# A change to a kernel

A Trainium2 kernel in raw Bass. Each change is traced through the code before it is run; then its result is given, and at the end why.

## The inputs

From the reference program:

~~~python
D_MODEL = 1024
BATCH = 1
SEQ = 512
DEPTH = 1
N_Q_HEADS = 8
N_KV_HEADS = 2
HEAD_DIM = 64
Q_GROUP = N_Q_HEADS // N_KV_HEADS
ATT_WIDTH = N_Q_HEADS * HEAD_DIM
KV_WIDTH = N_KV_HEADS * HEAD_DIM
WINDOW = 128
ATT_BLOCK = 128
SGU_WIDTH = D_MODEL // 2
SGU_GROUPS = 8
SGU_GROUP_DIM = SGU_WIDTH // SGU_GROUPS
SGU_CHUNK = 128
N_BRANCHES = 2
IN_WIDTH = ATT_WIDTH + 2 * KV_WIDTH + 2 * SGU_WIDTH + N_BRANCHES * D_MODEL
D_FF = 256 * ((8 * D_MODEL // 3 + 255) // 256)
CONV_WIDTH = 3
NORM_EPS = 1e-6
NEG_INF = -1e30
N_META = 16
GRID_W = 64
EPS = 1e-6
MLA_HEADS = 8
MLA_NOPE = 128
MLA_ROPE = 64
MLA_V = 128
MLA_Q_RANK = 256
MLA_KV_RANK = 256
MLA_WIDTH = MLA_HEADS * MLA_V
ROPE_BASE = 10000.0
Q_BLOCK = 128
NA_HEADS = 16
NA_HEAD_DIM = 64
NA_WIDTH = NA_HEADS * NA_HEAD_DIM
NA_WIN_R = 8
NA_WIN_C = 16
D_INNER = MLA_WIDTH + NA_WIDTH
IN_SIZES = (MLA_Q_RANK, MLA_KV_RANK, MLA_ROPE, MLA_WIDTH, NA_WIDTH, NA_WIDTH, NA_WIDTH, NA_WIDTH)
D_IN_PROJ = sum(IN_SIZES)
def setup_inputs(seed=0):
    out = dict(first_inputs(seed))
    for name, value in second_inputs(seed + 1).items():
        if name != "x":
            out[name + "_2"] = value
    return out
def setup_inputs(seed=0):
    import zlib
    import numpy as np
    out = dict(_drawn_inputs(seed))
    spreads = {}
    factors = {'q_norm': 7.686,
     'k_norm': 8.0,
     'sinks': 22.154,
     'sgu_norm': 4.438,
     'conv_b': 4.075,
     'meta_tokens_2': 3.235,
     'norm_w_2': 8.0,
     'q_lat_norm_w_2': 8.0,
     'kv_lat_norm_w_2': 8.0,
     'mla_qn_w_2': 8.0,
     'mla_qpe_w_2': 8.0,
     'mla_kn_w_2': 8.0,
     'mla_kpe_w_2': 8.0,
     'na_q_norm_w_2': 8.0,
     'na_k_norm_w_2': 8.0,
     'na_meta_bias_2': 7.627}
    for name, (base, spread) in spreads.items():
        noise = np.random.default_rng([zlib.crc32(name.encode()), seed]).standard_normal(out[name].shape)
        drawn = base * np.exp(spread * noise) if base else spread * noise
        out[name] = jnp.asarray(drawn.astype(out[name].dtype))
    for name, factor in factors.items():
        out[name] = (out[name] * factor).astype(out[name].dtype)
    return out
~~~

## The kernel

This version passes the check below. Parts that the changes do not touch are left out, as marked.

~~~python
from contextlib import ExitStack
import numpy as np
import concourse.bass as bass
from concourse import mybir
ACT = mybir.ActivationFunctionType
ALU = mybir.AluOpType
AX = mybir.AxisListType
F32 = mybir.dt.float32
F32R = mybir.dt.float32r
P = 128
D = 1024
KT = D // P
S = 512
META = 16
# ... lines 15 to 17 left out
ATT_H, KV_H, HD = 8, 2, 64
# ... lines 19 to 34 left out
N_MLA = N_LAT + 5
N_OM = N_MLA + 16
N_NA = N_OM + 8
# ... lines 38 to 46 left out
END = META + HALF_TILE
NA_W = [END + META + P, META + 2 * P, META + 2 * P, P + END]
NA_K = [0, END, END + META + P, END + META + 2 * P]
NA_KEYS = 2 * END + META + 3 * P
NA_OFF = [0, END + META + P, END + 2 * META + P, END + 3 * META + 3 * P]
NA_COLS = 2 * END + 3 * META + 4 * P
NA_FULL = [1, 2, 2, 1]
NA_WIN = [END + META, META, 0, 0]
NA_META = [0, 0, 2 * P, P]
NA_ENDS = [END, META, META, END]
NA_SLOT = [0, 0, 0, 1]
# ... lines 58 to 66 stand in the diff
            q_lat_norm_w_2, kv_lat_norm_w_2, w_uq_2, w_ukv_2, mla_qn_w_2, mla_qpe_w_2, mla_kn_w_2,
            mla_kpe_w_2, na_q_norm_w_2, na_k_norm_w_2, na_meta_bias_2, w_out_2, rel_bias,
            c_ident, c_blocks, c_rot, c_cos, c_sin, c_dist, c_slope, c_mask, out):
    with ExitStack() as ctx:
        def sb(name, shape, dt=F32, at=ctx):
            return at.enter_context(nc.sbuf_tensor(name, shape, dt))
# ... lines 73 to 135 left out
        with ExitStack() as three:
# ... lines 137 to 172 left out
            with ExitStack() as a:
# ... lines 174 to 179 left out
                nk_high = sb("nk_high", [P, NA_KEYS], F32R, a)
                nk_low = sb("nk_low", [P, NA_KEYS], F32R, a)
                nq_high = sb("nq_high", [P, S], F32R, a)
                nq_low = sb("nq_low", [P, S], F32R, a)
# ... lines 184 to 187 left out
                ne = sb("ne", [P, 2, 2, META + 2 * P], F32, a)
# ... lines 189 to 197 left out
        ps = ctx.enter_context(nc.psum_tensor("ps", [P, 8, 512], F32))
# ... lines 199 to 202 left out
        def half_tiles(ap, first, n):
# ... lines 204 to 206 left out
            return bass.AP(tensor=ap.tensor, offset=ap.offset + first, ap=[list(d) for d in ap.ap[:-1]] + dims)
# ... lines 208 to 218 left out
        strip_used = sem("strip_used")
        def strip_sources(n, i):
            def cols(w, c, k0=0, kn=KT):
                v = w[0].rearrange("(k p) c -> p k c", p=P)
                h = (kn + 1) // 2
                return [(slice(0, P), (a, b), P, v[:, k0 + a:k0 + b, bass.ds(c, P)])
# ... lines 225 to 227 left out
            if n < N_GATE:
# ... lines 229 to 232 left out
                return [("c", g * HD, HD, v[:, :, g * 256 + (m - 2) * HD:g * 256 + (m - 1) * HD])
# ... lines 234 to 236 left out
            if n < N_OUT:
                m = n - N_MERGE
                c = i * P + ((m - m % 4) * P + (m % 4) // 2 * 256)
                if m % 2 == 1:
                    v = w_oa[0].rearrange("(g j d) c -> g d j c", g=2, d=HD)
                    return [(slice(g * HD, g * HD + HD), (0, 4), 256, v[g][:, :, bass.ds(c, 256)])
                            for g in range(2)]
                v = w_ob[0].rearrange("(k p) c -> p k c", p=P)
                return [(slice(0, P), (a, a + 2), 256, v[:, a:a + 2, bass.ds(c, 256)]) for a in (0, 2)]
# ... lines 246 to 260 left out
            if n < N_OM:
                g, gate = divmod(n - N_MLA, 2)
                if gate:
# ... lines 264 to 268 left out
            if n < N_NA:
                m = cols(w_out_2, (n - N_OM + i) * P)
                if (n - N_OM) % 2 == 0:
                    v = w_out_2[0].rearrange("(k p) c -> p k c", p=P)
                    m = m[:1] + [(slice(0, P), (a, b), P, v[:, a:b, bass.ds((n - N_OM + i) * P, P)])
                                 for a, b in ((4, 7), (7, 8))]
                return m
            if n < N_ON:
                m = n - N_NA
                pair, s = (m - m % 4) // 4, m % 4
                c = (2624, 1600, 3648, 4672)[s]
                return cols(w_in_2, i * (P // 4) + pair * P + c)
# ... lines 281 to 283 left out
            return [(slice(0, P), (k, k + 1), 512, v[:, k:k + 1, :]) for k in range(2)]
        def load_strip(sp, n, i=0):
# ... lines 286 to 288 left out
            for load in strip_sources(n, i):
# ... lines 290 to 292 left out
                elif load[0] == "h":
                    _, c, row, src = load
                    dst = slot.rearrange("p (b k c) -> p b k c", b=2, k=2)[:, c // 512, :, 0:row]
                elif load[0] == "twice":
# ... lines 297 to 307 left out
        def make_high(dve, n, i=0):
            if isinstance(i, int) and n + i >= N_END:
                return
            dve.wait_ge(landed[n % RAW], i * 16 + 32 * (n // RAW + 1))
            if N_MLA <= n < N_NA and (n - N_MLA) % 2 == 0:
                dve.wait_ge(s["twice_in"], i * 8 + 16 * ((n - N_MLA) // 2 + 1))
            if n >= RING:
                dve.wait_ge(strip_used, i + (n - RING + 1))
            dve.tensor_copy(w_high[:, n % RING, :], w_raw[:, n % RAW, :]).then_inc(high_made, 1)
# ... lines 317 to 320 left out
        def split_here(dve, n):
            make_high(dve, n)
# ... lines 323 to 326 left out
        def product(pe, acc, n, col, step, tiles, moving, first=True, last=True, ks=None, width=P, ready=None):
            for k in range(*(ks or (0, tiles))):
# ... lines 329 to 333 left out
                pe.matmul(acc, wh, mh, start=first and k == 0, stop=False)
# ... lines 335 to 337 left out
        def product_two(pe, banks, n, high, low, done, ks=(0, KT), used=None, moving=None):
            for k in range(*ks):
                mh, ml = (moving or hx)(k)
                at = slice(k * P, (k + 1) * P)
# ... lines 342 to 353 left out
        def product_wide(pe, bank, n, col, step, tiles, high, low, ks=None):
            for k in range(*(ks or (0, tiles))):
                c = col + k * step
                wh, wl = w_high[:, n % RING, c:c + P], w_low[:, n % RING, c:c + P]
                for wt, mt, one_, end in ((wh, high, k == 0, False), (wh, low, False, False),
                                          (wl, high, False, k == tiles - 1)):
                    for h in range(2):
                        done = pe.matmul(ps[:, bank + h, 0:HALF], wt, mt[:, k, h * HALF:h * HALF + HALF],
                                         start=one_, stop=end)
# ... lines 363 to 367 left out
        names = """consts_in more_in ident_in x_in x_rest_in meta_in ones_set in_turned x_ready cols_ready gain_ready
# ... lines 369 to 383 left out
            q_sq q_sq_low q_kept q_sum q_root q_normed n_high n_low nv_kept nv_turned nv_ready g_part g_done
            t_scored t_masked t_neg t_exp t_inv t_probs t_turned t_copied_a t_copied_b t_summed t_y
            t_high t_low
# ... lines 387 to 389 left out
        ends = {
# ... lines 391 to 400 left out
            "na": [("t_low", 9)],
# ... lines 402 to 426 left out
        def norm_square(act, t, k, src, n=S):
            if k >= 2 and t >= 2:
                act.wait_ge(s["norm_added"], 6 * (t - 2) + max(k - 2, 1))
            elif k >= 2:
# ... lines 431 to 460 left out
        def _(sp):
# ... lines 462 to 488 left out
            for n0, n1, step in ((N_GATE, N_MERGE, 4), (N_MERGE, N_OUT, 4), (N_OUT, N_UP, 4), (N_UP, N_DOWN, 4)):
                with sp.Fori(0, (n1 - n0) // step) as turn:
                    i = turn * step
# ... lines 492 to 505 left out
            for n0, n1 in ((N_MLA, N_OM), (N_OM, N_NA)):
                with sp.Fori(0, (n1 - n0) // 4) as turn:
                    i = turn * 4
# ... lines 509 to 536 left out
            for half in range(2):
                for t in range(4):
                    if half == 0:
                        sp.wait_ge(s["out_left"], t + 1)
                    elif t % 2:
# ... lines 542 to 544 left out
                    d = slice(half * 512, half * 512 + 512)
# ... lines 546 to 552 left out
        def _(pool):
# ... lines 554 to 576 left out
            for n0, n1 in ((N_GATE, N_MERGE), (N_MERGE, N_OUT)):
                with pool.Fori(0, (n1 - n0) // 4) as turn:
                    i = turn * 4
# ... lines 580 to 587 left out
            with pool.Fori(0, 11) as turn:
                i = turn * 4
# ... lines 590 to 616 left out
            def head(i, c, more=True):
# ... lines 618 to 621 left out
                ahead = N_MLA + 2 * (c + 1) + 3
# ... lines 623 to 629 left out
                make_low(pool, ahead, i * 4)
                m_low(i, c + 1, 0)
                m_low(i, c + 1, 2)
                make_low(pool, ahead + 1, i * 4)
# ... lines 634 to 675 left out
            def low_of(i, c, m):
                pool.wait_ge(s["n_high"], i * 4 + (2 * c + m + 1))
                dst, src, hi = ((nk_low[:], nk_n[:], nk_high[:]), (nq_low[:], nq_f, nq_high[:]))[m]
                pool.tensor_tensor(dst, src, hi.bitcast(F32), ALU.subtract).then_inc(s["n_low"], 1)
            def y_parts(i, c):
                pool.wait_ge(s["t_high"], i * 2 + (c + 1))
                at = bass.ds(i * 2 + c, 1)
                pool.tensor_tensor(y_low[:, at, :], ny[:].rearrange("p (o q) -> p o q", o=1),
                                   y_high[:, at, :].bitcast(F32), ALU.subtract).then_inc(s["t_low"], 1)
            def pair(i, c, more=True):
                if more:
                    ahead = N_NA + 4 * (c + 2)
# ... lines 688 to 690 left out
                    make_low(pool, ahead, i * 8)
# ... lines 692 to 695 left out
                if more:
                    squares_low(i, c + 1, 1)
                    make_low(pool, ahead + 1, i * 8)
# ... lines 699 to 702 left out
                    make_low(pool, ahead + 2, i * 8)
                    make_low(pool, ahead + 3, i * 8)
# ... lines 705 to 722 left out
            pair(0, 0)
            with pool.Fori(0, 3) as i:
                pair(i, 1)
                pair(i, 2)
            pair(3, 1, more=False)
# ... lines 728 to 730 left out
        def _(pe):
# ... lines 732 to 816 left out
            def sv_turn(c):
                if c == 0:
                    pe.wait_ge(s["sv_normed"], 4)
                elif c == 1:
# ... lines 821 to 828 left out
            for m in range(6):
# ... lines 830 to 835 left out
                elif m == 2:
                    pe.wait_ge(s["ws_made"], 2)
                elif m == 4:
                    sv_turn(0)
                    sv_turn(1)
                elif m == 5:
                    sv_turn(2)
                    sv_turn(3)
                for part, ks in enumerate(cuts[m]):
# ... lines 845 to 849 left out
                    elif m >= 2 and part == 0:
# ... lines 851 to 868 left out
            def a_scores(j, t, first=False):
# ... lines 870 to 872 left out
                if not first:
                    pe.wait_ge(s["a_masked"], j * 8 + 2 * t)
                for h in range(2):
                    mm = pe.matmul(ps[:, h, 0:w], q_st[h * HD:(h + 1) * HD, t * P:(t + 1) * P],
                                   k_t[h * HD:(h + 1) * HD, (t + 1) * P - w:(t + 1) * P], start=True, stop=True)
# ... lines 878 to 887 left out
            def a_weigh(j, t):
# ... lines 889 to 892 left out
                for a, kt in enumerate(ks):
                    for h in range(2):
                        d = slice(h * HD, (h + 1) * HD)
# ... lines 896 to 898 left out
            def a_pair(j, more=True):
                for t in range(4):
# ... lines 901 to 903 left out
                    elif t:
# ... lines 905 to 910 left out
                    elif more:
# ... lines 912 to 917 left out
            a_scores(0, 0, first=True)
# ... lines 919 to 924 left out
            for u in range(4):
                if u >= 2:
                    pe.wait_ge(s["m_part"], 4 * (u - 1))
                for turn, b in enumerate((1, 0)):
                    n = N_MERGE + 2 * u + turn
                    pe.wait_ge(low_made, n + 1)
                    if u == 0 and turn == 1:
                        after(pe, "att")
                    for m in range(2):
                        mm = product(pe, ps[:, 4 * turn + 2 * (u % 2) + m, :], n, m * P, 2 * P, 4,
# ... lines 935 to 976 left out
            def kv_rows(m, k0, k1):
                pe.wait_ge(low_made, N_LAT + m + 1)
                for k in range(k0, k1):
# ... lines 980 to 983 left out
            def kpe_rows(k0, k1):
                if k0 == 0:
                    pe.wait_ge(low_made, N_LAT + 5)
                    pe.wait_ge(s["lat_root"], 3)
                mm = product_wide(pe, 0, N_LAT + 4, 0, P, KT, h_high, h_low, ks=(k0, k1))
# ... lines 989 to 1017 left out
            def m_scores(i, c, t, first=False):
                z_, q = c % 2, slice(t * P, (t + 1) * P)
# ... lines 1020 to 1022 left out
                if not first:
                    pe.wait_ge(s["s_exp"], i * 8 + (4 * c + t))
                for b in range(2):
                    k = slice(b * HALF, (b + 1) * HALF)
# ... lines 1027 to 1030 left out
                    if first and b == 0:
# ... lines 1032 to 1035 left out
            def m_turn(i, c, t):
# ... lines 1037 to 1043 left out
                elif t == 0:
# ... lines 1045 to 1048 left out
            def m_weigh(i, c, p):
                z_, q = c % 2, slice(p * 2 * P, (p + 1) * 2 * P)
# ... lines 1051 to 1061 left out
            def m_project(i, c, what):
# ... lines 1063 to 1071 left out
                elif what == 3:
# ... lines 1073 to 1077 left out
                else:
                    if what == 2:
                        pe.wait_ge(s["p_root"], i * 10 + (heads(c, 6, 4) + 2 * nth(c, 1) + 1))
                    elif c:
# ... lines 1082 to 1084 left out
            def m_sums(i, c, item):
# ... lines 1086 to 1094 left out
                elif item == 2:
# ... lines 1096 to 1176 left out
            def early(m, ks):
                if ks[0] == 0:
                    pe.wait_ge(low_made, N_OM + m + 1)
                product(pe, ps[:, OM_BANK[m], :], N_OM + m, 0, P, KT, yx, last=False, ks=ks)
            def last(m):
                pe.wait_ge(s["s_low"], 9)
                product(pe, ps[:, OM_BANK[m], :], N_OM + m, 0, P, KT, yx, first=False, ks=(7, 8)).then_inc(strip_used, 1)
            def last_head(i, c):
# ... lines 1185 to 1187 left out
                early(0, (0, 6))
# ... lines 1189 to 1192 left out
                early(1, (0, 5))
# ... lines 1194 to 1196 left out
                early(0, (6, 7))
                early(1, (5, 7))
                m_weigh(i, c, 0)
                pe.wait_ge(s["mv_low_"], 8)
                early(2, (0, 2))
                m_scores(i, c, 3)
                m_turn(i, c, 2)
                early(2, (2, 7))
                m_turn(i, c, 3)
                early(3, (0, 3))
                m_weigh(i, c, 1)
                early(3, (3, 5))
                last(0)
                early(3, (5, 7))
# ... lines 1211 to 1240 left out
            m_scores(0, 0, 0, first=True)
# ... lines 1242 to 1244 left out
                head_then_odd(i, 2)
            last_head(3, 1)
            after(pe, "mla")
            for m in range(4, 8):
                pe.wait_ge(low_made, N_OM + m + 1)
                if m == 7:
# ... lines 1251 to 1268 stand in the diff
                    pe.wait_ge(s["t_copied_a"], i * 8 + (4 * c + t))
                for a in range(NA_FULL[t]):
                    for h in range(2):
                        o = (2 * a + h) * P
                        k = NA_WIN[t] + a * P
                        pe.transpose(ps[:, 2, o:o + P], ne[:, t % 2, h, k:k + P], ident[:])
                if c or t:
                    pe.wait_ge(s["t_copied_b"], i * 8 + (4 * c + t))
                for h in range(2):
                    mm = pe.transpose(ps[0:NA_ENDS[t], 3, h * P:(1 + h) * P],
                                      ne[:, t % 2, h, NA_META[t]:NA_META[t] + NA_ENDS[t]], ident[:])
                mm.then_inc(s["t_turned"], 1)
            def weigh(i, c, p):
# ... lines 1282 to 1284 left out
                if p == 0:
                    pe.wait_ge(s["nv_ready"], i * 2 + (c + 1))
                if c or p:
                    pe.wait_ge(s["t_y"], i * 4 + (2 * c + p))
                for a, q in (((0, slice(0, 2 * P)), (1, slice(P, 2 * P))), ((1, slice(0, 2 * P)), (0, slice(0, P))))[p]:
                    for h in range(2):
                        d = slice(h * HD, (h + 1) * HD)
                        pe.matmul(ps[d, 4, q], nv[:, z_, a + p, d], np_[:, a, h, q], start=a == p, stop=False)
                for h in range(2):
                    d = slice(h * HD, (h + 1) * HD)
                    mm = pe.matmul(ps[d, 4, 0:2 * P], nv_end[:, z_, p, d], np_end[:, p, h, :], start=False, stop=True)
                mm.then_inc(s["t_summed"], 1)
            def project(i, c, m, half=None):
                n = N_NA + 4 * c + m
                if half != 1:
                    pe.wait_ge(low_made, i * 8 + (n + 1))
                cut = 6 if m == 3 and c == 0 else 4
                ks = {None: (0, 8), 0: (0, cut), 1: (cut, 8)}[half]
                if m in (0, 2):
                    mm = product_wide(pe, 5, n, 0, P, KT, h_high, h_low, ks)
                else:
                    mm = product(pe, ps[:, 4 if m == 3 and c == 0 else 7, :], n, 0, P, KT, hx, ks=ks)
                if half != 0:
                    mm.then_inc(strip_used, 1)
            def sums(i, c, m):
                pe.wait_ge(s["q_sq_low"], i * 4 + (2 * c + m + 1))
                pe.wait_ge(s["q_kept"], i * 4 + (2 * c + m + 1))
                for part in (sq_high, sq_low):
                    one_, end = part is sq_high, part is sq_low
                    if m:
                        mm = pe.matmul(ps[:, 7, :], blocks_r[:], part[:, 0:S], start=one_, stop=end)
                    else:
                        for h in range(2):
                            mm = pe.matmul(ps[:, 5 + h, 0:HALF], blocks_r[:], part[:, h * HALF:(h + 1) * HALF],
                                           start=one_, stop=end)
                mm.then_inc(s["q_sum"], 1)
            def turn_v(i, c):
                pe.wait_ge(s["nv_kept"], i * 2 + (c + 1))
                for a in range(3):
                    pe.transpose(ps[:, 5, a * P:(a + 1) * P], nvf[:, END + a * P:END + (a + 1) * P], ident[:])
                for e, of in enumerate((nvf[:, 0:END], nvf_end[:])):
                    mm = pe.transpose(ps[0:END, 6, e * P:(e + 1) * P], of, ident[:])
                mm.then_inc(s["nv_turned"], 1)
            def out_rows(half, t):
                for k in range(4):
                    pe.matmul(ps[:, OUT_BANK[half][t], k * P:(k + 1) * P], x_t[:, 4 * half + k, t * P:(t + 1) * P],
                              ident[:], is_transpose=True, start=k == 0, stop=False)
            def out_part(half, j, t, o):
                acc, k, q = ps[:, OUT_BANK[half][t], :], 2 * j + o, slice(t * P, (t + 1) * P)
                c, slot = slice(o * 512, (o + 1) * 512), (N_ON + 4 * half + j) % RING
                pe.matmul(acc, y_high[:, k, q], w_high[:, slot, c], start=False, stop=False)
                pe.matmul(acc, y_low[:, k, q], w_high[:, slot, c], start=False, stop=False)
                return pe.matmul(acc, y_high[:, k, q], w_low[:, slot, c], start=False, stop=(j, o) == (3, 1))
            def early(cuts):
# ... lines 1339 to 1385 stand in the diff
            sums(0, 0, 0)
            project(0, 0, 3, 0)
            sums(0, 0, 1)
            pe.wait_ge(s["q_root"], 1)
# ... lines 1390 to 1404 stand in the diff
            after(pe, "na")
            for t in range(4):
                out_part(0, 3, t, 1).then_inc(s["out_turned"], 1)
            for t in range(4):
                out_rows(1, t)
            for j in range(4):
                pe.wait_ge(low_made, N_ON + 4 + j + 1)
                for t in range(4):
                    out_part(1, j, t, 0)
                    mm = out_part(1, j, t, 1)
# ... lines 1415 to 1419 left out
        def _(act):
# ... lines 1421 to 1430 left out
            for half in range(2):
# ... lines 1432 to 1436 left out
                two_ = slice(2 * half, 2 * half + 2)
# ... lines 1438 to 1475 left out
            def i1_root(j):
# ... lines 1477 to 1481 left out
                act.activation(root[:, j % 2, 0:S], ps[:, j % 2, :], ACT.Ln, bias=eps[:, 0:1], scale=1.0 / HD)\
# ... lines 1483 to 1620 left out
            def m_root(i, c, item):
# ... lines 1622 to 1626 left out
                elif c:
# ... lines 1628 to 1635 left out
            def m_high_of(i, c, item):
# ... lines 1637 to 1640 left out
                own = slice(c % 2 * 64, c % 2 * 64 + 64)
# ... lines 1642 to 1657 left out
            def y_rounded(i, c, q=slice(0, S)):
                act.wait_ge(s["s_y"], i * 4 + (2 * c + q.stop // (2 * P)))
                act.activation(y_high[:, bass.ds(i * 2 + c, 1), q], gy[:, q].rearrange("p (o q) -> p o q", o=1), ACT.Copy)\
                    .then_inc(s["s_high"], 1)
# ... lines 1662 to 1671 left out
            def head_then_even(i, c):
# ... lines 1673 to 1677 left out
                y_rounded(i, c - 1)
# ... lines 1679 to 1693 left out
            def head_then_odd(i, c):
# ... lines 1695 to 1699 left out
                if c:
                    m_sigmoid(i, c)
                    y_rounded(i, c - 1)
# ... lines 1703 to 1715 left out
            def last_head(i, c):
# ... lines 1717 to 1719 left out
                y_rounded(i, c - 1)
# ... lines 1721 to 1723 left out
                y_rounded(i, c, slice(0, 2 * P))
# ... lines 1725 to 1760 left out
            y_rounded(3, 1, slice(2 * P, S))
            after(act, "mla")
            def expo(i, c, t):
                w = NA_W[t]
                act.wait_ge(s["t_masked"], i * 16 + (8 * c + 2 * t + 2))
                act.activation(nm[:, t % 2, 0, :], nm[:, t % 2, 3, :], ACT.Copy, scale=-1.0).then_inc(s["t_neg"], 1)
                act.wait_ge(s["t_neg"], i * 8 + (4 * c + t + 1))
                for h in range(2):
                    act.activation(ne[:, t % 2, h, 0:w], ne[:, t % 2, h, 0:w], ACT.Exp,
                                   bias=nm[:, t % 2, 0, h:h + 1], accum_out=nm[:, t % 2, 1, h:h + 1])\
                        .then_inc(s["t_exp"], 1)
            def copy_a(i, c, t):
                n, a = NA_FULL[t], NA_SLOT[t]
                act.wait_ge(s["t_turned"], i * 8 + (4 * c + t + 1))
                act.activation(np_[:, a:a + n, :, t % 2 * P:(t % 2 + 1) * P], turned(n), ACT.Copy)\
                    .then_inc(s["t_copied_a"], 1)
            def square(i, c, m):
                act.wait_ge(strip_used, i * 8 + (N_NA + 4 * c + m + 1))
                src = wide(5) if m == 0 else ps[:, 7, :]
                dst = halves(sq[:, 0, :]) if m == 0 else sq[:, 1, 0:S]
                act.activation(dst, src, ACT.Square).then_inc(s["q_sq"], 1)
                dst = halves(sq_high[:, 0:L]) if m == 0 else sq_high[:, 0:S]
                act.activation(dst, src, ACT.Square).then_inc(s["q_sq"], 1)
            def root_ln(i, c, m):
                act.wait_ge(s["q_sum"], i * 4 + (2 * c + m + 1))
                if c:
                    act.wait_ge(s["q_normed"], i * 6 + (3 * c + m - 1))
                src = wide(5) if m == 0 else ps[:, 7, :]
                dst = halves(root[:, 0, :]) if m == 0 else root[:, 1, 0:S]
                act.activation(dst, src, ACT.Ln, bias=eps[:, 0:1], scale=1.0 / HD).then_inc(s["q_root"], 1)
            def root_exp(i, c, m):
                n = L if m == 0 else S
                act.wait_ge(s["q_root"], i * 8 + (4 * c + 2 * m + 1))
                act.activation(root[:, m, 0:n], root[:, m, 0:n], ACT.Exp, scale=-0.5).then_inc(s["q_root"], 1)
            def high_of(i, c, m):
                act.wait_ge(s["q_normed"], i * 6 + (3 * c + m + 2))
                if c:
                    act.wait_ge(s["t_scored"], i * 8 + 4 * c)
                dst, src = ((nk_high[:], nk_n[:]), (nq_high[:], nq_f))[m]
                act.activation(dst, src, ACT.Copy).then_inc(s["n_high"], 1)
            def keep_v(i, c):
                act.wait_ge(strip_used, i * 8 + (N_NA + 4 * c + 3))
                if c:
                    act.wait_ge(s["nv_turned"], i * 2 + c)
                act.activation(halves(nvf), wide(5), ACT.Copy)
                act.activation(nvf_end[:, 0:META], ps[:, 5, 0:META], ACT.Copy)
                act.activation(nvf_end[:, META:END], ps[:, 6, HALF - HALF_TILE:HALF], ACT.Copy).then_inc(s["nv_kept"], 1)
            def gate(i, c):
                act.wait_ge(strip_used, i * 8 + (N_NA + 4 * c + 4))
                if c > 1:
                    act.wait_ge(s["t_y"], i * 4 + (2 * c - 2))
                g = ng[:, c % 2, :]
                act.activation(g, ps[:, 7 if c else 4, :], ACT.Exp, scale=-1.0).then_inc(s["g_part"], 1)
                act.wait_ge(s["g_part"], i * 6 + (3 * c + 1))
                act.activation(g, g, ACT.Ln, bias=1.0).then_inc(s["g_part"], 1)
                act.wait_ge(s["g_part"], i * 6 + (3 * c + 2))
                act.activation(g, g, ACT.Exp, scale=-1.0).then_inc(s["g_part"], 1)
            def place_v(i, c):
                act.wait_ge(s["nv_turned"], i * 2 + (c + 1))
                act.activation(nv[:, c % 2, :, :], ps[:, 5, 0:3 * P].rearrange("p (a d) -> p a d", d=P), ACT.Copy)
                act.activation(nv_end[:, c % 2, :, :], ps[0:END, 6, 0:2 * P].rearrange("p (e d) -> p e d", d=P),
                               ACT.Copy).then_inc(s["nv_ready"], 1)
            def y_rounded(i, c, q=slice(0, S)):
# ... lines 1824 to 1859 stand in the diff
            root_exp(0, 0, 0)
            root_ln(0, 0, 1)
            root_exp(0, 0, 1)
            high_of(0, 0, 0)
# ... lines 1864 to 1876 stand in the diff
                act.activation(y_tok[:, t, 0:512], ps[:, OUT_BANK[0][t], :], ACT.Copy).then_inc(s["out_left"], 1)
            for t in (1, 3):
                act.wait_ge(s["out_turned"], 4 + t + 1)
                act.activation(y_tok[:, t, 512:D], ps[:, OUT_BANK[1][t], :], ACT.Copy).then_inc(s["out_left"], 1)
            act.wait_ge(s["out_left"], 6)
            act.dma_start(out[0].rearrange("(r g c) d -> g c r d", g=CG, c=16)[3][8:16, :, 512:D], y_tok[64:P, 3, 512:D])\
                .then_inc(s["out_stored"], 16)
        @block.vector
        def _(dve):
# ... lines 1886 to 1905 left out
            make_high(dve, 0)
            for k in range(KT):
# ... lines 1908 to 1910 left out
                if k == 3:
                    make_high(dve, 1)
            make_high(dve, 2)
# ... lines 1914 to 1918 left out
            dve.tensor_scalar(aq_gain[:], col(V_AQ), HD ** -0.5, None, ALU.mult).then_inc(s["gain_ready"], 1)
            dve.tensor_scalar(nq_gain[:], col(V_NQ), HD ** -0.5, None, ALU.mult).then_inc(s["gain_ready"], 1)
            make_high(dve, 3)
# ... lines 1922 to 1926 left out
            for n in range(N_SGU + 1, N_QKV):
                make_high(dve, n + 3)
# ... lines 1929 to 1945 left out
            make_high(dve, N_QKV + 3)
# ... lines 1947 to 1951 left out
            make_high(dve, N_QKV + 4)
            make_high(dve, N_QKV + 5)
# ... lines 1954 to 1956 left out
            for m in range(3, 6):
# ... lines 1958 to 1961 left out
                make_high(dve, N_QKV + m + 3)
# ... lines 1963 to 1975 left out
            def a_masked(j, c, t, n):
# ... lines 1977 to 1979 left out
                make_high(dve, n, j * 4)
# ... lines 1981 to 2001 left out
            def a_parts(j, c, t):
                q = slice(t * P, (t + 1) * P)
# ... lines 2004 to 2009 left out
            def a_pair(j, c, more=True):
                for t in range(4):
# ... lines 2012 to 2019 left out
                    elif more:
                        a_bias(j, c + 1)
                        a_masked(j, c + 1, 0, N_GATE + 4 * c + 3 + 4)
                    else:
                        make_high(dve, N_GATE + 16 + 3)
# ... lines 2025 to 2035 left out
            for u in range(4):
                for m in range(2):
                    o = 2 * u + m
                    if o:
                        make_high(dve, N_MERGE + o + 3)
# ... lines 2041 to 2051 left out
            def add_out(n0, banks, done, i, lag, more):
                for m in range(4):
# ... lines 2054 to 2056 left out
                    make_high(dve, n0 + m + lag, i * 4)
# ... lines 2058 to 2070 left out
            make_high(dve, N_UP + 3)
# ... lines 2072 to 2074 left out
            def up_turn(i, c):
                for m in range(4):
                    ct = 2 * c + m % 2 + FT * (m // 2)
                    src = zg[:, m, :] if c == 0 and m < 2 else ps[:, m, :]
                    if c:
                        make_high(dve, N_UP + 4 * c + m + 3, i * 4)
                    elif m < 3:
                        make_high(dve, N_UP + m + 4)
# ... lines 2083 to 2104 left out
            with dve.Fori(0, 2) as i:
                for m in range(4):
                    for part in range(3):
                        make_high(dve, N_DOWN + 3 * m + part + 3, i * 12)
# ... lines 2109 to 2118 left out
            make_high(dve, N_LAT + 3)
# ... lines 2120 to 2169 left out
            def m_rest(i, c, t):
                q = slice(t % 2 * P, (t % 2 + 1) * P)
# ... lines 2172 to 2202 left out
            def m_pe_low(i, c):
                dve.wait_ge(s["x_high"], i * 6 + (3 * c + 2))
                own, other = (slice(h * 64, h * 64 + 64) for h in (c % 2, 1 - c % 2))
# ... lines 2206 to 2211 left out
            def m_place_v(i, c):
# ... lines 2213 to 2215 left out
                r = slice(64, 64 + META)
                dve.tensor_tensor(mv_meta[r, c % 2, :], ps[r, 3, 0:P], mv_meta[r, c % 2, :].bitcast(F32),
                                  ALU.subtract).then_inc(s["mv_low_"], 1)
            def m_gated(i, c, p):
                q = slice(p * 2 * P, (p + 1) * 2 * P)
# ... lines 2221 to 2225 left out
            def head_then_even(i, c):
                ahead = N_MLA + 2 * (c + 1) + 3
# ... lines 2228 to 2230 left out
                make_high(dve, ahead, i * 4)
# ... lines 2232 to 2250 left out
                make_high(dve, ahead + 1, i * 4)
                m_place_v(i, c + 1)
            def head_then_odd(i, c):
                ahead = N_MLA + 2 * (c + 1) + 3
# ... lines 2255 to 2260 left out
                if c == 0:
                    make_high(dve, N_MLA + 4)
# ... lines 2263 to 2269 left out
                make_high(dve, ahead, i * 4)
# ... lines 2271 to 2280 left out
                make_high(dve, ahead + 1, i * 4)
# ... lines 2282 to 2286 left out
            def last_head(i, c):
# ... lines 2288 to 2292 left out
                make_high(dve, N_OM + 3)
# ... lines 2294 to 2300 left out
                m_y_rest(slice(0, 2 * P), 8)
                m_gated(i, c, 1)
                m_y_rest(slice(2 * P, S), 9)
            make_high(dve, N_MLA + 2)
# ... lines 2305 to 2328 left out
            make_high(dve, N_MLA + 3)
# ... lines 2330 to 2337 left out
            for m in range(8):
                dve.wait_ge(strip_used, N_OM + m + 1)
                dve.tensor_tensor(x_t[:, m, :], x_t[:, m, :], ps[:, OM_BANK[m], :], ALU.add)\
                    .then_inc(s["om_added"], 1)
                make_high(dve, N_OM + m + 4)
            after(dve, "om")
            def masked(i, c, t):
# ... lines 2345 to 2354 stand in the diff
                w = NA_W[t]
                dve.wait_ge(s["t_exp"], i * 16 + (8 * c + 2 * t + 2))
                dve.reciprocal(nm[:, t % 2, 2, :], nm[:, t % 2, 1, :]).then_inc(s["t_inv"], 1)
                dve.wait_ge(s["t_inv"], i * 8 + (4 * c + t + 1))
                for h in range(2):
                    p = dve.tensor_scalar(ne[:, t % 2, h, 0:w], ne[:, t % 2, h, 0:w], nm[:, t % 2, 2, h:h + 1],
                                          None, ALU.mult)
                p.then_inc(s["t_probs"], 1)
            def copy_b(i, c, t):
                q = slice(t % 2 * P, (t % 2 + 1) * P)
                dve.wait_ge(s["t_turned"], i * 8 + (4 * c + t + 1))
                n = NA_ENDS[t]
                dve.tensor_copy(np_end[0:n, t // 2, :, q], ps[0:n, 3, 0:2 * P].rearrange("p (h q) -> p h q", h=2))\
                    .then_inc(s["t_copied_b"], 1)
            def gated(i, c, p):
                dve.wait_ge(s["t_summed"], i * 4 + (2 * c + p + 1))
                if p == 0:
                    dve.wait_ge(s["g_done"], i * 2 + (c + 1))
                    if c:
                        dve.wait_ge(s["t_low"], i * 2 + c)
                q = slice(p * 2 * P, (p + 1) * 2 * P)
                dve.tensor_tensor(ny[:, q], ps[:, 4, 0:2 * P], ng[:, c % 2, q], ALU.mult).then_inc(s["t_y"], 1)
            def keep(i, c, m):
                dve.wait_ge(s["q_sq"], i * 8 + (4 * c + 2 * m + 2))
                if c:
                    dve.wait_ge(s["n_low"], i * 4 + (2 * c + m - 1))
                if m == 0:
                    dve.tensor_copy(halves(nk_f[:]), wide(5)).then_inc(s["q_kept"], 1)
                else:
                    dve.tensor_copy(nq_f, ps[:, 7, :]).then_inc(s["q_kept"], 1)
            def normed(i, c, m):
                dve.wait_ge(s["q_root"], i * 8 + (4 * c + 2 * m + 2))
                if m == 1:
                    dve.scalar_tensor_tensor(nq_f, nq_f, nq_gain[:, 0:1], root[:, 1, 0:S], ALU.mult, ALU.mult)\
                        .then_inc(s["q_normed"], 1)
                    return
                for to, at, n in ((0, 0, END), (END + META, END, 3 * P), (NA_KEYS - HALF_TILE, L - HALF_TILE, HALF_TILE),
                                  (END, 0, META), (NA_KEYS - END, 0, META)):
                    nk = dve.scalar_tensor_tensor(nk_n[:, to:to + n], nk_f[:, at:at + n], col(V_NK),
                                                  root[:, 0, at:at + n], ALU.mult, ALU.mult)
                nk.then_inc(s["q_normed"], 2)
# ... lines 2396 to 2433 stand in the diff
            normed(0, 0, 0)
# ... lines 2435 to 2448 stand in the diff
                    .then_inc(s["t_low"], 1)
            y_rest(slice(0, 2 * P), 8)
            gated(3, 1, 1)
            y_rest(slice(2 * P, S), 9)
            for n in range(N_ON + 4, N_END):
                make_high(dve, n)
# ... lines 2455 to 2464 left out
def _constants():
# ... lines 2466 to 2480 left out
    def window(first, at, n):
        c0 = np.clip(at + cq - 8, 0, GW - 16)
        k = first + ck[:n]
# ... lines 2484 to 2510 left out
~~~

## The check

Each version is built for the chip and then run in the instruction-level simulator with its race detector on. The run must end, and the outputs must be finite and agree with the reference within bounds. A version can fail by a data race, a semaphore race, a deadlock, NaN or inf, wrong values, a read of memory that it has not written, or a refusal by the build. The simulator fills memory that was never written with NaN and refuses most reads of bytes that still belong to an earlier tile.

## Change 1, to the kernel above

~~~diff
--- before.py
+++ after.py
@@ -58,9 +58,10 @@
 OUT_BANK = [[5, 6, 7, 0], [1, 2, 3, 4]]
 GATE_BANK = [6, 7, 4, 5]
 OM_BANK = [7, 5, 2, 3, 0, 1, 4, 7]
-ON_CUT = [[(0, 0, 0), (0, 0, 1), (0, 1, 0)], [(0, 1, 1), (1, 0, 0), (1, 0, 1)], [(1, 1, 0), (1, 1, 1), (2, 0, 0)],
-          [(2, 0, 1), (2, 1, 0), (2, 1, 1)], [(0, 2, 0), (0, 2, 1), (1, 2, 0)], [(1, 2, 1), (2, 2, 0), (2, 2, 1)],
-          [(3, 0, 0), (3, 1, 0)], [(3, 2, 0)]]
+NA_COL = [0, NA_W[0], 0, NA_W[2]]
+ON_CUT = [[(0, 0, 0), (0, 0, 1)], [(0, 1, 0), (0, 1, 1), (1, 0, 0), (1, 0, 1), (1, 1, 0), (1, 1, 1)],
+          [(2, 0, 0), (2, 0, 1)], [(2, 1, 0), (2, 1, 1)],
+          [(0, 2, 0), (0, 2, 1), (1, 2, 0), (1, 2, 1), (2, 2, 0), (2, 2, 1)], [(3, 0, 0), (3, 1, 0), (3, 2, 0)]]
 MASK_COLS = 7 * P
 def program(nc, x, mix_norm, w_in, q_norm, k_norm, sinks, sgu_norm, w_s, b_s, w_oa, w_ob, w_out,
             ffn_norm, w_up, conv_w, conv_b, w_down, meta_tokens_2, norm_w_2, w_in_2,
@@ -1251,18 +1252,20 @@
                     pe.wait_ge(s["om_added"], 1)
                 product(pe, ps[:, OM_BANK[m], :], N_OM + m, 0, P, KT, yx).then_inc(strip_used, 1)
             pe.wait_ge(s["om_added"], 2)
-            def scores(i, c, t, first=False):
-                w, k0 = NA_W[t], NA_K[t]
-                if t == 0:
+            def scores(i, c, p, first=False):
+                if p == 0:
                     pe.wait_ge(s["n_low"], i * 4 + (2 * c + 2))
                 if not first:
-                    pe.wait_ge(s["t_masked"], i * 16 + (8 * c + 2 * t))
-                for q_, k_, one_, end in ((nq_high, nk_high, True, False), (nq_high, nk_low, False, False),
-                                          (nq_low, nk_high, False, True)):
-                    for h in range(2):
-                        d = slice(h * HD, (h + 1) * HD)
-                        mm = pe.matmul(ps[:, h, 0:w], q_[d, t * P:(t + 1) * P], k_[d, k0:k0 + w], start=one_, stop=end)
-                mm.then_inc(s["t_scored"], 1)
+                    pe.wait_ge(s["t_masked"], i * 16 + (8 * c + 4 * p))
+                for t in (2 * p, 2 * p + 1):
+                    w, k0, o = NA_W[t], NA_K[t], NA_COL[t]
+                    for q_, k_, one_, end in ((nq_high, nk_high, True, False), (nq_high, nk_low, False, False),
+                                              (nq_low, nk_high, False, True)):
+                        for h in range(2):
+                            d = slice(h * HD, (h + 1) * HD)
+                            mm = pe.matmul(ps[:, h, o:o + w], q_[d, t * P:(t + 1) * P], k_[d, k0:k0 + w],
+                                           start=one_, stop=end)
+                    mm.then_inc(s["t_scored"], 1)
             def turn(i, c, t):
                 pe.wait_ge(s["t_probs"], i * 8 + (4 * c + t + 1))
                 if c or t:
@@ -1339,47 +1342,55 @@
                 for j, t, o in cuts:
                     if (t, o) == (0, 0):
                         pe.wait_ge(low_made, N_ON + j + 1)
+                    if (j, t, o) == (0, 2, 0):
+                        pe.wait_ge(s["g_done"], 8)
+                    if (j, t) == (3, 0):
+                        pe.wait_ge(s["t_low"], 7)
                     if (j, o) == (0, 0):
                         out_rows(0, t)
                     out_part(0, j, t, o)
-            def pair(i, c, more=True):
-                for t in range(4):
-                    if more:
-                        if t == 0:
-                            pe.wait_ge(s["nv_ready"], i * 2 + (c + 1))
-                        elif t == 1:
-                            pe.wait_ge(s["g_done"], i * 2 + (c + 1))
-                        else:
-                            pe.wait_ge(s["q_root"], i * 8 + (4 * c + 2 * t + 1))
-                        project(i, c + 1, t, 0)
-                    else:
-                        if t == 0:
-                            pe.wait_ge(s["nv_ready"], 8)
-                            pe.wait_ge(s["t_low"], 6)
-                        elif t == 2:
-                            pe.wait_ge(s["g_done"], 8)
-                        elif t == 3:
-                            pe.wait_ge(s["t_low"], 7)
-                        early(ON_CUT[2 * t])
-                    if t == 0 and c:
-                        weigh(i, c - 1, 1)
-                    elif t == 2:
-                        weigh(i, c, 0)
-                    if more and t == 2:
-                        sums(i, c + 1, 1)
-                    elif more and t == 3:
-                        turn_v(i, c + 1)
-                    turn(i, c, t)
-                    if t < 3:
-                        scores(i, c, t + 1)
-                    elif more:
-                        scores(i, c + 1, 0)
-                    if more and t == 1:
-                        sums(i, c + 1, 0)
-                    if more:
-                        project(i, c + 1, t, 1)
-                    else:
-                        early(ON_CUT[2 * t + 1])
+            def pair(i, c, first=False):
+                pe.wait_ge(s["nv_ready"], i * 2 + (c + 1))
+                project(i, c + 1, 0, 0)
+                if c:
+                    weigh(i, c - 1, 1)
+                scores(i, c, 0, first)
+                project(i, c + 1, 0, 1)
+                pe.wait_ge(s["g_done"], i * 2 + (c + 1))
+                project(i, c + 1, 1, 0)
+                sums(i, c + 1, 0)
+                turn(i, c, 0)
+                project(i, c + 1, 1, 1)
+                turn(i, c, 1)
+                pe.wait_ge(s["q_root"], i * 8 + (4 * c + 5))
+                project(i, c + 1, 2, 0)
+                weigh(i, c, 0)
+                scores(i, c, 1)
+                sums(i, c + 1, 1)
+                project(i, c + 1, 2, 1)
+                pe.wait_ge(s["q_root"], i * 8 + (4 * c + 7))
+                project(i, c + 1, 3, 0)
+                turn_v(i, c + 1)
+                turn(i, c, 2)
+                project(i, c + 1, 3, 1)
+                turn(i, c, 3)
+            def last_pair(i, c):
+                pe.wait_ge(s["nv_ready"], 8)
+                pe.wait_ge(s["t_low"], 6)
+                early(ON_CUT[0])
+                weigh(i, c - 1, 1)
+                scores(i, c, 0)
+                early(ON_CUT[1])
+                turn(i, c, 0)
+                early(ON_CUT[2])
+                turn(i, c, 1)
+                early(ON_CUT[3])
+                weigh(i, c, 0)
+                scores(i, c, 1)
+                early(ON_CUT[4])
+                turn(i, c, 2)
+                early(ON_CUT[5])
+                turn(i, c, 3)
             project(0, 0, 0)
             after(pe, "om")
             project(0, 0, 1)
@@ -1390,15 +1401,16 @@
             project(0, 0, 2)
             project(0, 0, 3, 1)
             turn_v(0, 0)
-            scores(0, 0, 0, first=True)
-            pair(0, 0)
+            pair(0, 0, first=True)
             with pe.Fori(0, 3) as i:
                 pair(i, 1)
                 pair(i, 2)
-            pair(3, 1, more=False)
+            last_pair(3, 1)
+            out_rows(0, 3)
+            out_part(0, 0, 3, 0)
+            out_part(0, 0, 3, 1).then_inc(strip_used, 1)
             weigh(3, 1, 1)
-            out_rows(0, 3)
-            for j in range(3):
+            for j in range(1, 3):
                 out_part(0, j, 3, 0)
                 out_part(0, j, 3, 1).then_inc(strip_used, 1)
             out_part(0, 3, 3, 0)
@@ -1824,36 +1836,39 @@
                 act.wait_ge(s["t_y"], i * 4 + (2 * c + q.stop // (2 * P)))
                 act.activation(y_high[:, bass.ds(i * 2 + c, 1), q], ny[:, q].rearrange("p (o q) -> p o q", o=1),
                                ACT.Copy).then_inc(s["t_high"], 1)
-            def pair(i, c, more=True):
-                copy_a(i, c, 0)
+            def pair(i, c):
+                expo(i, c, 0)
                 expo(i, c, 1)
                 if c:
                     y_rounded(i, c - 1)
-                if more:
-                    square(i, c + 1, 0)
+                square(i, c + 1, 0)
+                copy_a(i, c, 0)
+                root_ln(i, c + 1, 0)
+                root_exp(i, c + 1, 0)
                 copy_a(i, c, 1)
-                if more:
-                    root_ln(i, c + 1, 0)
+                square(i, c + 1, 1)
                 expo(i, c, 2)
-                if more:
-                    root_exp(i, c + 1, 0)
-                    square(i, c + 1, 1)
+                root_ln(i, c + 1, 1)
+                expo(i, c, 3)
+                root_exp(i, c + 1, 1)
+                high_of(i, c + 1, 0)
+                keep_v(i, c + 1)
+                high_of(i, c + 1, 1)
                 copy_a(i, c, 2)
-                if more:
-                    root_ln(i, c + 1, 1)
+                place_v(i, c + 1)
+                copy_a(i, c, 3)
+                gate(i, c + 1)
+            def last_pair(i, c):
+                expo(i, c, 0)
+                expo(i, c, 1)
+                y_rounded(i, c - 1)
+                copy_a(i, c, 0)
+                copy_a(i, c, 1)
+                expo(i, c, 2)
                 expo(i, c, 3)
-                if more:
-                    root_exp(i, c + 1, 1)
-                    high_of(i, c + 1, 0)
-                    keep_v(i, c + 1)
-                    high_of(i, c + 1, 1)
-                else:
-                    y_rounded(i, c, slice(0, 2 * P))
+                y_rounded(i, c, slice(0, 2 * P))
+                copy_a(i, c, 2)
                 copy_a(i, c, 3)
-                if more:
-                    place_v(i, c + 1)
-                    expo(i, c + 1, 0)
-                    gate(i, c + 1)
             square(0, 0, 0)
             root_ln(0, 0, 0)
             square(0, 0, 1)
@@ -1864,13 +1879,12 @@
             high_of(0, 0, 1)
             keep_v(0, 0)
             place_v(0, 0)
-            expo(0, 0, 0)
             gate(0, 0)
             pair(0, 0)
             with act.Fori(0, 3) as i:
                 pair(i, 1)
                 pair(i, 2)
-            pair(3, 1, more=False)
+            last_pair(3, 1)
             y_rounded(3, 1, slice(2 * P, S))
             for t in range(4):
                 act.wait_ge(s["out_turned"], t + 1)
@@ -2345,10 +2359,11 @@
                 w = NA_W[t]
                 if t == 0:
                     dve.wait_ge(s["nb_ready"], i * 32 + (16 * c + 16))
-                dve.wait_ge(s["t_scored"], i * 8 + (4 * c + t + 1))
+                if t % 2 == 0:
+                    dve.wait_ge(s["t_scored"], i * 8 + (4 * c + t + 2))
                 dve.memset(nm[:, t % 2, 4, :], 0.0)
                 for h in range(2):
-                    dve.tensor_tensor_reduce(ne[:, t % 2, h, 0:w], ps[:, h, 0:w],
+                    dve.tensor_tensor_reduce(ne[:, t % 2, h, 0:w], ps[:, h, NA_COL[t]:NA_COL[t] + w],
                                              nb[:, c % 2, h, NA_OFF[t]:NA_OFF[t] + w], 1.0, -3e38, ALU.add, ALU.max,
                                              nm[:, t % 2, 3, h:h + 1]).then_inc(s["t_masked"], 1)
             def probs(i, c, t):
@@ -2396,38 +2411,48 @@
             def gate(i, c):
                 dve.wait_ge(s["g_part"], i * 6 + (3 * c + 3))
                 dve.tensor_tensor(ng[:, c % 2, :], ps[:, 7 if c else 4, :], ng[:, c % 2, :], ALU.mult).then_inc(s["g_done"], 1)
-            def pair(i, c, more=True):
+            def pair(i, c):
                 ahead = N_NA + 4 * (c + 2)
                 gate(i, c)
                 if c:
                     gated(i, c - 1, 1)
+                masked(i, c, 0)
                 masked(i, c, 1)
+                probs(i, c, 0)
+                keep(i, c + 1, 0)
+                make_high(dve, ahead, i * 8)
+                probs(i, c, 1)
                 copy_b(i, c, 0)
+                normed(i, c + 1, 0)
+                copy_b(i, c, 1)
+                keep(i, c + 1, 1)
+                make_high(dve, ahead + 1, i * 8)
+                gated(i, c, 0)
+                masked(i, c, 2)
+                masked(i, c, 3)
+                probs(i, c, 2)
+                normed(i, c + 1, 1)
+                probs(i, c, 3)
+                make_high(dve, ahead + 2, i * 8)
+                copy_b(i, c, 2)
+                copy_b(i, c, 3)
+                make_high(dve, ahead + 3, i * 8)
+            def last_pair(i, c):
+                gate(i, c)
+                gated(i, c - 1, 1)
+                masked(i, c, 0)
+                masked(i, c, 1)
+                probs(i, c, 0)
                 probs(i, c, 1)
-                if more:
-                    keep(i, c + 1, 0)
-                    make_high(dve, ahead, i * 8)
+                copy_b(i, c, 0)
+                copy_b(i, c, 1)
+                gated(i, c, 0)
                 masked(i, c, 2)
-                copy_b(i, c, 1)
-                if more:
-                    normed(i, c + 1, 0)
+                masked(i, c, 3)
                 probs(i, c, 2)
-                if more:
-                    keep(i, c + 1, 1)
-                    make_high(dve, ahead + 1, i * 8)
-                gated(i, c, 0)
-                masked(i, c, 3)
+                probs(i, c, 3)
                 copy_b(i, c, 2)
-                if more:
-                    normed(i, c + 1, 1)
-                probs(i, c, 3)
-                if more:
-                    make_high(dve, ahead + 2, i * 8)
-                    masked(i, c + 1, 0)
                 copy_b(i, c, 3)
-                if more:
-                    probs(i, c + 1, 0)
-                    make_high(dve, ahead + 3, i * 8)
             keep(0, 0, 0)
             keep(0, 0, 1)
             make_high(dve, N_NA + 4)
@@ -2435,14 +2460,12 @@
             normed(0, 0, 1)
             make_high(dve, N_NA + 5)
             make_high(dve, N_NA + 6)
-            masked(0, 0, 0)
-            probs(0, 0, 0)
             make_high(dve, N_NA + 7)
             pair(0, 0)
             with dve.Fori(0, 3) as i:
                 pair(i, 1)
                 pair(i, 2)
-            pair(3, 1, more=False)
+            last_pair(3, 1)
             def y_rest(q, n):
                 dve.wait_ge(s["t_high"], n)
                 dve.tensor_tensor(y_low[:, 7, q], ny[:, q], y_high[:, 7, q].bitcast(F32), ALU.subtract)\
~~~

### Trace

1. Hunks in order.
- Constants: `NA_COL` new; `ON_CUT` regrouped into six lists.
- PE `scores`: two query tiles per call into banks 0/1 at column `NA_COL[t]`; wait `t_masked` 8c+4p.
- PE `early`: takes over the waits `g_done` 8 and `t_low` 7; `pair` reordered, `last_pair` new.
- PE tail: first `scores` moves into `pair(0,0)`; `out_rows(0,3)` and j=0 (bank 0) move before `weigh(3,1,1)`.
- ACT `pair`/`last_pair` reordered; prologue `expo(0,0,0)` removed.
- DVE `masked`: `t_scored` wait only for even t, value +2; read offset `NA_COL[t]`.
- DVE `pair`/`last_pair` reordered; prologue `masked`/`probs` removed.

Below, c is the effective index 2i+c, running 0..7.

2. Columns. `normed` covers END + 3P + HALF_TILE = L. L is left out; S+META = 528 gives HALF_TILE=64, END=80. Then NA_W = [224, 272, 272, 208], NA_COL = [0, 224, 0, 272]. Tile 1 spans 224..496, tile 3 spans 272..480, both inside 512 columns and clear of tiles 0 and 2. `masked` reads the same offsets.

3. Does `start=True` of tile 1 spoil tile 0 in the same bank? The Trainium skill, PSUM — Partial Sum Buffer, states that a first matmul clears the written-bits of the bank, not the data, and that harm comes only to a group still open. Tile 0's three matmuls per bank are all issued before tile 1's first. Bank h always takes rows `h*HD`, so two row tiles never share a bank. Tile 0's scores stay readable.

4. Banks 0/1. `masked(c,0)` waits `t_scored` 4c+2, `masked(c,2)` waits 4c+4: c=0 gives 2, 4; c=7 gives 30, 32. Both tiles are complete before DVE reads, and odd t follows behind that wait. `scores(c,p)` waits `t_masked` 8c+4p; `masked` adds 2 per tile, so (0,1) needs 4, (1,0) needs 8, (7,1) needs 60: every earlier read is done. The first call follows `after(pe, "om")`.

5. `ne` and `nm` slots. `masked(c,0/1)` overwrites `ne` slots 0/1, last read by `turn(c-1,2/3)`. The Trainium skill, TensorE: Matmul & The Clock Gate, states that matmuls finish in program order and that a transpose is a matmul; `scores(c,0)` is issued after `turn(c-1,3)`, so `t_scored` 4c+2 covers both. `scores(c,1)` follows `turn(c,1)`, which covers tiles 2/3. For `nm`: `expo(t-2)` → `t_exp` → `probs(t-2)` → `t_probs` → `turn` → `scores` → `masked(t)` → `t_masked` → `expo(t)`. Each reuse lies on that chain.

6. Banks 4..7 in the new PE `pair`.
- `project(c+1,0,·)` banks 5/6: `nv_ready` c+1, after `place_v(c)`.
- `project(c+1,1,0)` bank 7: `g_done` c+1; for c=0 ACT's `gate` came after `root_ln(0,1)` and `q_root` passed on to `root_exp`.
- `sums(c+1,0)` banks 5/6: `q_kept` 2c+3, itself behind `q_sq`. It does not touch the open group in bank 7.
- `project(c+1,2,0)`: `q_root` 4c+5 = `root_ln(c+1,0)`.
- `sums(c+1,1)` bank 7: `q_kept` 2c+4. `project(c+1,3,0)`: `q_root` 4c+7.
- `turn_v`: `nv_kept`. Bank 4: `weigh` waits `t_y`; `weigh(0,0)` comes after `g_done` 1.
All covered by printed waits.

7. SBUF operands. `square(c+1,1)` rewrites `sq_high` after `strip_used` of `project(c+1,1,1)`, which is issued after `sums(c+1,0)`. `copy_a(c,0)`/`copy_b` wait for `turn(c,0)`, issued after `weigh(c-1,1)`; tile 2's copies follow `weigh(c,0)`. `high_of(c+1,·)` waits `t_scored` 4c+4, the last read of `nk_high`/`nq_high`; `low_of` follows `n_high`. `place_v(c+1)` follows `turn_v(c+1)`, later than `weigh(c-1,1)`. ACT `gate(c+1)` waits `t_y` 2c, which is `gated(c-1,1)`. `gated(c,0)` waits `t_low` c.

8. Can the three queues block each other? Trip c:
- PE `scores(c,0)`, `project(c+1,0,1)`. DVE `gate`, `gated(c-1,1)` (after `weigh(c-1,1)`), `masked` 0/1. ACT `expo` 0/1, `y_rounded(c-1)`, `square(c+1,0)`. DVE `probs 0`, `keep(c+1,0)`.
- PE `sums(c+1,0)`, `turn 0`. ACT `copy_a 0`, `root_ln`, `root_exp`. DVE `probs 1`, `copy_b 0`, `normed(c+1,0)`. PE `project(c+1,1,1)`, `turn 1`.
- ACT `copy_a 1`, `square(c+1,1)`. DVE `copy_b 1`, `keep(c+1,1)`. PE `weigh(c,0)` (its first waits are left out), `scores(c,1)`, `sums(c+1,1)`. DVE `gated(c,0)`, `masked` 2/3.
- ACT `expo 2`, `root_ln(c+1,1)`, `expo 3`, `root_exp`, `high_of 0`, `keep_v` (strip of `project(c+1,2,1)`), `high_of 1` (after DVE `normed(c+1,1)`, which needs only `root_exp`). PE `turn_v`, `turn 2`, `project(c+1,3,1)`. ACT `copy_a 2`; DVE `copy_b 2`; PE `turn 3`.
Every wait of one of these three queues on another is met by work earlier in this sequence.

9. Weight ring. RING is left out; `make_high(N_OM+m+4)` behind `strip_used` N_OM+m+1 fits RING=4. Then `ahead+k` needs `project(c+1,k,1)`. `ahead` follows `keep(c+1,0)`, `ahead+1` follows `keep(c+1,1)`. `ahead+2` stands before `copy_b 2`, and `project(c+1,2,1)` does not need that copy. `ahead+3` is last. DVE's order of `keep`, `make_high`, `gated`, `normed` among themselves, on which the Pool sequence hangs, is kept. Parts of Pool's `pair` are left out.

10. `nb`. `masked(c,0)` now waits `nb_ready` 16c+16 at the start of trip c, not in trip c-1. The loader of `nb` and its waits are left out, so whether the next load can be in flight during this wait is not decided by the printed lines.

11. `last_pair`. `ON_CUT` lists j=0..2 with t=0..2 and both o (18 cuts) plus (3,t,0) for t=0..2, each once; (0,t,0) comes first for each t, so `out_rows` opens each bank. Banks 5/6 follow `nv_ready` 8, bank 7 follows `g_done` 8 at (0,2,0). k=0..5 need `t_low` 6; k=6 at (3,0,0) waits `t_low` 7, fed by `y_rounded(6)`, third in ACT's list. `low_made` is awaited at (j,0,0), before any other use of strip j. ACT `y_rounded(7, 0:256)` needs `t_y` 15 from `gated(7,0)`, which precedes `masked 2`.

12. Tail. Does `out_rows(0,3)` write bank 0 while `masked(7,3)` still reads it? `turn(7,3)` waits `t_probs` 32; `probs(7,3)` waited `t_exp` 64; `expo(7,3)` waited `t_masked` 64. The write is ordered behind the read. `weigh` in between uses bank 4, so bank 0's open group is untouched. `strip_used` still gains three increments for j=0..2.

13. Removed prologue blocks carried waits on `n_low` 2, `nb_ready` 16, `t_scored`, `t_masked` 2, `t_exp` 2; all reappear in `pair(0,0)`. Totals stay at `t_scored` 32 and `t_masked` 64.

14. Weighing. The printed lines show no race, cycle or changed arithmetic. The riskiest new access is `out_rows(0,3)` into bank 0, closed by `pe.wait_ge(s["t_probs"], ...)` in `turn(3,1,3)`; next is the shared score bank, closed by `t_scored` at `4*c + t + 2`. The residual risk is a semaphore race on `nb_ready` in unprinted code. The forecast is a pass.

Verdict before the run: it passes the check (chance of passing: 72 in 100).

### Result

The version passed the check. It also gave the right result on a Trainium2 chip.

## Why change 1 passed

A near version failed with a data race:

~~~text
PsumBankConflict: PSUM bank conflict (core 0): DVE READ(ps) and the earlier PE WRITE(ps) both use PSUM bank 0, partitions 0-31, and nothing orders them: the earlier instruction is PE instruction #4789 and engine DVE is only synchronized with PE instructions through #4784.
Prior Instruction I-5281 :  PE Matmult out=[dt.float32@ps_set+224:[[4096, 128], [1, 272]]] in=[dt.float32r@nk_high_set+80:[[560, 64], [1, 272]], dt.float32r@nq_low_set+128:[[512, 64], [1, 128]]] start_tensor_calc=False stop_tensor_calc=True tile_size=(64, 128) tile_position=(0, 0) 
[cut]
~~~

From that version to this one:

~~~diff
--- before.py
+++ after.py
@@ -2360,5 +2360,6 @@
                 if t == 0:
                     dve.wait_ge(s["nb_ready"], i * 32 + (16 * c + 16))
-                dve.wait_ge(s["t_scored"], i * 8 + (4 * c + t + 1))
+                if t % 2 == 0:
+                    dve.wait_ge(s["t_scored"], i * 8 + (4 * c + t + 2))
                 dve.memset(nm[:, t % 2, 4, :], 0.0)
                 for h in range(2):
~~~

The change puts two score tiles into each of banks 0 and 1. Tile 0 takes columns 0..224 and tile 1 takes 224..496, issued back to back with no wait between them. The Trainium skill, PSUM — Partial Sum Buffer, states that two engines on one bank and quadrant collide even at disjoint columns. So `masked` may not read until both tiles are written.

The line `dve.wait_ge(s["t_scored"], i * 8 + (4 * c + t + 2))` ensures this, with values 2 and 4 on the first pair. The next `scores` waits on `t_masked` at `8 * c + 4 * p`, after all earlier reads.

The near version waited for `4 * c + t + 1`, which covers tile 0 only. Its message names the last bank-0 matmul of tile 1: `ps_set+224`, 272 columns, `nq_low_set+128`, `stop_tensor_calc=True`. That matmul is the fifth of tile 1's six, which matches #4789 against #4784. The DVE read is likely `masked` reading `ps[:, 0, 0:224]`.

The same `t + 1` wait was safe in the original kernel. There each `scores` call wrote one tile and first waited on `t_masked` at `8 * c + 2 * t`. The near version on a chip: not run.

The trace in hindsight. Step 4 decided it: `t_scored` at 2, 4 … 30, 32 covers both tiles before DVE reads. 

Step 14 ranked `out_rows(0,3)` above the shared score bank; the near version failed at the shared bank.

Four steps rested on left-out lines or a guess:
- Step 2 guessed L; the message confirms END = 80, offset 224 and width 272.
- Step 8 rested on the unprinted first waits of `weigh` and on Pool's `squares_low`.
- Step 9 inferred RING = 4.
- Step 10 left the `nb` loader open.

The pass settles the `nb_ready` doubt and the deadlock doubt for the simulator run.

To carry over. When a change packs two matmul results into one PSUM bank and quadrant at different columns and issues them back to back, check that the reader's first wait counts the last write into that bank. Where the two results share a quadrant, a wait for only the columns it reads is not enough.
